# A change to a kernel

A Trainium2 kernel in Tile. Each change is traced through the code before it is run; then its result is given, and at the end why.

## The inputs

From the reference program:

~~~python
D_MODEL = 1024
BATCH = 1
SEQ = 256
DEPTH = 2
GRID_W = 64
CTX_LEN = 256
D_MIX = D_MODEL
F_GROUPS = 4
F_GROUP_DIM = 64
F_WIDTH = F_GROUPS * F_GROUP_DIM
MLA_HEADS = 8
QK_NOPE_DIM = 64
QK_ROPE_DIM = 32
V_HEAD_DIM = 64
MLA_WIDTH = MLA_HEADS * V_HEAD_DIM
Q_LORA_RANK = 256
KV_LORA_RANK = 128
CONV_WIDTH = D_MIX - F_WIDTH - MLA_WIDTH
CONV_KERNEL = 31
D_IN = F_WIDTH + Q_LORA_RANK + KV_LORA_RANK + QK_ROPE_DIM + 2 * CONV_WIDTH
SPLITS = (F_WIDTH,
          F_WIDTH + Q_LORA_RANK,
          F_WIDTH + Q_LORA_RANK + KV_LORA_RANK,
          F_WIDTH + Q_LORA_RANK + KV_LORA_RANK + QK_ROPE_DIM)
D_FF = 4 * D_MODEL
N_MOD = 6
ROPE_BASE = 10000.0
ROPE_AXIS_DIM = QK_ROPE_DIM // 2
ATTN_SCALE = (QK_NOPE_DIM + QK_ROPE_DIM) ** -0.5
Q_BLOCK = 128
EPS = 1e-6
DEPTH_2 = 1
N_BRANCH = 3
MIX_W = D_MODEL // 2
RWKV_HEAD = 64
RWKV_HEADS = MIX_W // RWKV_HEAD
RWKV_DECAY_RANK = 64
RWKV_A_RANK = 64
RWKV_G_RANK = 128
RWKV_GN_EPS = RWKV_HEAD * 1e-5
S5_GROUP = 16
def setup_inputs(seed=0):
    out = dict(first_inputs(seed))
    for name, value in second_inputs(seed + 1).items():
        if name != "x":
            out[name + "_2"] = value
    return out
def setup_inputs(seed=0):
    import zlib
    import numpy as np
    out = dict(_drawn_inputs(seed))
    spreads = {}
    factors = {'norm1_g': 3.886,
     'q_norm_g': 8.0,
     'kv_norm_g': 8.0,
     'b_dw': 8.0,
     'conv_ln_g': 4.95,
     'conv_ln_b': 8.0,
     'norm_mix_2': 3.165,
     'rw_w_up_2': 2.75,
     'rw_a0_2': 5.663,
     'rw_k_k_2': 64.0,
     'rw_k_a_2': 7.025,
     'rw_ln_w_2': 37.313,
     'rw_ln_b_2': 41.993,
     's5_a_re_2': 64.0,
     's5_a_im_2': 38.024,
     's5_b_re_2': 52.368,
     's5_b_im_2': 54.104,
     's5_c_re_2': 54.04,
     's5_c_im_2': 52.2,
     's5_log_step_2': 42.744,
     's5_b_glu_2': 64.0,
     'gla_norm_2': 7.646,
     'norm_mem_2': 8.0,
     'norm_xattn_2': 8.0,
     'norm_ffn_2': 17.091,
     'ffn_conv_b_2': 17.455,
     'norm_final_2': 7.968}
    for name, (base, spread) in spreads.items():
        noise = np.random.default_rng([zlib.crc32(name.encode()), seed]).standard_normal(out[name].shape)
        drawn = base * np.exp(spread * noise) if base else spread * noise
        out[name] = __import__('jax').numpy.asarray(drawn.astype(out[name].dtype))
    for name, factor in factors.items():
        out[name] = (out[name] * factor).astype(out[name].dtype)
    return out
~~~

## The kernel

This version passes the check below. Parts that the changes do not touch are left out, as marked.

~~~python
from contextlib import ExitStack
import numpy as np
import concourse.bacc as bacc
import concourse.bass as bass
import concourse.tile as tile
from concourse import mybir
from concourse.bass_utils import run_bass_kernel_spmd
F32 = mybir.dt.float32
F32R = mybir.dt.float32r
U32 = mybir.dt.uint32
AF = mybir.ActivationFunctionType
ALU = mybir.AluOpType
AX = mybir.AxisListType
PSUM = bass.MemoryType.PSUM
P = 128
T = 256
D = 1024
KD = D // P
HEADS = 8
DECAY = float(np.exp(-0.5))
def pack_w(w, kt, mc):
    m = w.shape[1]
    return np.ascontiguousarray(
        w.reshape(kt, P, m // mc, mc).transpose(2, 1, 0, 3).reshape(m // mc, P, kt * mc)
    )
def cols(v):
    return v.reshape(-1, P).T
def feat(a):
    return a.T.reshape(-1, P, a.shape[0]).transpose(1, 0, 2)
def constants():
# ... lines 31 to 38 left out
    for g in range(2):
        s = slice(g * 64, g * 64 + 64)
        bd[s, 0, s] = np.cos(a64) / 128.0
        bd[s, 1, s] = np.sin(a64) / 128.0
# ... lines 43 to 47 left out
    inv = (10000.0 ** (-np.arange(0, 16, 2, dtype=np.float32) / 16)).astype(np.float32)
    row = (n // 64).astype(np.float32)
    col = (n % 64).astype(np.float32)
    ang = np.concatenate([row[:, None] * inv, col[:, None] * inv], axis=-1).astype(np.float64)
# ... lines 52 to 90 left out
C_OFF, C_ARR, C_LEN = constants()
# ... lines 92 to 117 left out
W_OUT_CHUNK = 256
# ... lines 119 to 187 left out
class Prog:
    def __init__(self, nc, tc, a, voff, es, dump=None):
        self.nc, self.tc, self.a, self.voff, self.es = nc, tc, a, voff, es
        self.n = 0
        self.dump_to = dump
        pool = es.enter_context(tc.tile_pool(name="const", bufs=1))
        self.cp = pool
        self.cst = {"a": pool.tile([P, C_LEN["a"]], F32, name="cst_a")}
        nvec = sum(n for _, n in voff.values())
        self.vec = pool.tile([P, nvec], F32, name="vec")
        self.wp = es.enter_context(tc.tile_pool(name="wp", bufs=1))
        self.ps = es.enter_context(tc.tile_pool(name="ps", bufs=1, space=PSUM))
        self.sm = es.enter_context(tc.tile_pool(name="sm", bufs=8))
        self.x2 = [pool.tile([P, T], F32, name=f"x2_{m}") for m in range(KD)]
    def nm(self, s):
        self.n += 1
        return f"{s}_{self.n}"
    def c(self, name):
        p, o, n = C_OFF[name]
        return self.cst[p][:, o:o + n]
    def load_cst(self, part, pool):
        self.cst[part] = pool.tile([P, C_LEN[part]], F32, name="cst_" + part)
        o = sum(C_LEN[q] for q in C_LEN if q < part)
        self.nc.sync.dma_start(self.cst[part], self.a["cst"][:, o:o + C_LEN[part]])
    def v(self, name):
        o, n = self.voff[name]
        return self.vec[:, o:o + n]
    def eps(self, k):
        return self.c("eps")[:, k:k + 1]
    def mark(self, label):
        pass
    def dump(self, name, ap):
        if self.dump_to is not None and name in self.dump_to:
            self.nc.sync.dma_start(self.a[name], ap)
    def psum(self, tag="mm", bufs=3):
        return self.ps.tile([P, 512], F32, tag=tag, bufs=bufs, name=self.nm(tag))
    RAW, HL = 3, 3
    def raw(self, src, f):
        w = self.wp.tile([P, 2048], F32, tag="raw", bufs=self.RAW, name=self.nm("raw"))
        self.nc.sync.dma_start(w[:, :f], src)
        return w
    def wsplit(self, src, kt, mc):
        nc = self.nc
        w = self.raw(src, kt * mc)
        kh = max(1, 1024 // mc)
        parts = []
        for k0 in range(0, kt, kh):
            s, e = k0 * mc, min(kt, k0 + kh) * mc
            h = self.wp.tile([P, 1024], F32R, tag="wh", bufs=self.HL, name=self.nm("wh"))
            l = self.wp.tile([P, 1024], F32R, tag="wl", bufs=self.HL, name=self.nm("wl"))
            nc.scalar.copy(h[:, :e - s], w[:, s:e])
            nc.vector.tensor_sub(l[:, :e - s], w[:, s:e], h[:, :e - s].bitcast(F32))
            parts.append((h, l))
        def block(k, c, n=P):
            h, l = parts[k // kh]
            o = (k % kh) * mc + c
            return h[:, o:o + n], l[:, o:o + n]
        return block
    def split(self, src, hi, lo):
        self.nc.scalar.copy(hi, src)
        self.nc.vector.tensor_sub(lo, src, hi.bitcast(F32))
    def mm3(self, out, lh, ll, rh, rl, start, stop):
        mm = self.nc.tensor.matmul
        mm(out, lh, rh, start=start, stop=False)
        mm(out, lh, rl, start=False, stop=False)
        mm(out, ll, rh, start=False, stop=stop)
    def linear(self, w, kt, mc, rhs, n, evac, chunks=None, m0=0, lead=False):
        chunks = range(w.shape[0]) if chunks is None else chunks
        m = m0
        for ci in chunks:
            wb = self.wsplit(w[ci], kt, mc)
            if lead and ci == chunks[0]:
                nj = mc // P
                nn = [n(m + j) if callable(n) else n for j in range(nj)]
                pss = [self.psum() for _ in range(nj)]
                for k in range(kt):
                    rh, rl = rhs[k]
                    for j, ps in enumerate(pss):
                        self.mm3(ps[:, :nn[j]], *wb(k, j * P), rh[:, :nn[j]], rl[:, :nn[j]], k == 0, k == kt - 1)
                for ps in pss:
                    evac(m, ps)
                    m += 1
                continue
            for j in range(mc // P):
                nn = n(m) if callable(n) else n
                ps = self.psum()
                for k in range(kt):
                    rh, rl = rhs[k]
                    self.mm3(ps[:, :nn], *wb(k, j * P), rh[:, :nn], rl[:, :nn], k == 0, k == kt - 1)
                evac(m, ps)
                m += 1
    def rstd(self, tiles, n, dim, eps, ones="ones", out=None):
        nc = self.nc
        sqs = []
        for t in tiles:
            sq = self.tmp(n, "sq")
            nc.scalar.activation(sq, t, AF.Square)
            if len(tiles) > 2 and len(sqs) == 1 and t is not tiles[-1]:
                nc.gpsimd.tensor_add(sqs[0], sqs[0], sq)
            else:
                sqs.append(sq)
        ps = self.psum("ax")
        for k, sq in enumerate(sqs):
            nc.tensor.matmul(ps[:, :n], self.c(ones), sq, start=k == 0, stop=k == len(sqs) - 1)
        r = out if out is not None else self.tmp(n, "rstd")
        nc.scalar.activation(r, ps[:, :n], AF.Ln, bias=self.eps(eps), scale=1.0 / dim)
        nc.scalar.activation(r, r, AF.Exp, scale=-0.5)
        return r
    def stt(self, out, in0, s, in1, op0=ALU.mult, op1=ALU.mult):
        self.nc.vector.scalar_tensor_tensor(out, in0, s, in1, op0=op0, op1=op1)
    def tmp(self, n, name="tmp"):
        return self.tp.tile([P, self.NT], F32, tag="tmp", bufs=self.NTMP, name=self.nm(name))[:, :n]
    def hlt(self, n, name="hl"):
        return self.ap.tile([P, 2, n], F32R, tag="hl", bufs=self.NHL, name=self.nm(name))
    def hl(self, n, name="hl"):
        t = self.hlt(n, name)
        return t[:, 0, :], t[:, 1, :]
    def modulation(self, l):
        nc = self.nc
        mod = self.mods[l]
        w = self.a[f"w_mod{l}"]
        for r in range(3):
            self.mark(f"mod{l}")
            ps = self.psum("ax")
            for k in range(KD):
                raw = self.raw(w[r, k], 2048)
                for g in range(4):
                    nc.tensor.matmul(ps[32 * g:32 * g + 32, :], self.cs[:, k, :], raw[:, g * 512:g * 512 + 512],
                                     start=k == 0, stop=k == KD - 1, tile_position=(0, 32 * g))
                if k < KD - 1:
                    yield
                    self.mark(f"mod{l}")
            row = self.tmp(512, "mrow")
            nc.scalar.copy(row, ps)
            pt = self.psum("ax")
            for b in range(4):
                nc.tensor.transpose(pt[:, b * P:b * P + P], row[:, b * P:b * P + P], self.c("ident"))
            bm = self.v(f"b_mod{l}")[:, 16 * r:16 * r + 16].rearrange("p (g b) -> p b g", g=4)
            pv = pt.rearrange("p (b g e) -> p b g e", b=4, g=4)
            for i in range(2):
                nc.vector.tensor_add(
                    mod[:, i, 16 * r:16 * r + 16].rearrange("p (g b) -> p b g", g=4), pv[:, :, :, i], bm)
            yield
    def fill(self, n):
        for _ in range(n):
            while self.filler:
                try:
                    next(self.filler[0])
                    break
                except StopIteration:
                    self.filler.pop(0)
        self.mark("after_fill")
    def scale1(self, mod, chunk, g, name):
        s1 = self.cp.tile([P, 2, KD], F32, name=name)
        for i in range(2):
            self.stt(s1[:, i, :], mod[:, i, 8 * chunk:8 * chunk + 8], 1.0, g, ALU.add, ALU.mult)
        return s1
    def norm_mod(self, mod, s1, shift, streams):
        nc = self.nc
        n = T * len(streams)
        r = self.rstd([t[:, :n] for t in self.x], n, D, 0)
        out = []
        for k in range(KD):
            hi, lo = self.hl(512)
            t = self.tmp(n)
            for i in streams:
                s = slice(i * T, i * T + T)
                sh = mod[:, i, 8 * shift + k:8 * shift + k + 1]
                self.stt(t[:, s], self.x[k][:, s], s1[:, i, k:k + 1], r[:, s])
                nc.scalar.activation(hi[:, s], t[:, s], AF.Identity, bias=sh)
                self.stt(lo[:, s], t[:, s], sh, hi[:, s].bitcast(F32), ALU.add, ALU.subtract)
            out.append((hi, lo))
        return out
    def resid(self, mod, gate, streams):
        def evac(m, ps):
            for i in streams:
                s = slice(i * T, i * T + T)
                self.stt(self.x[m][:, s], ps[:, s], mod[:, i, 8 * gate + m:8 * gate + m + 1], self.x[m][:, s],
                         ALU.mult, ALU.add)
        return evac
    def softmax_T(self, ps, n, scale, ptp, q):
        nc = self.nc
        mx = self.sm.tile([P, 1], F32, tag="mx", name=self.nm("mx"))
        nc.vector.reduce_max(mx, ps[:, :n], axis=AX.X, negate=True)
        mb = self.sm.tile([P, 1], F32, tag="mb", name=self.nm("mb"))
        nc.vector.tensor_scalar_mul(mb, mx, scale)
        p = self.tmp(512, "prob")
        s = self.sm.tile([P, 1], F32, tag="sum", name=self.nm("sum"))
        nc.scalar.activation(p[:, :n], ps[:, :n], AF.Exp, bias=mb, scale=scale, accum_out=s)
        rc = self.sm.tile([P, 1], F32, tag="rc", name=self.nm("rc"))
        nc.vector.reciprocal(rc, s)
        nc.scalar.activation(p[:, :n], p[:, :n], AF.Copy, scale=rc)
        for kt in range(n // P):
            nc.tensor.transpose(ptp(kt)[:, q * P:q * P + P], p[:, kt * P:kt * P + P], self.c("ident"))
    def layer(self, l):
        nc = self.nc
        a = self.a
        last = l == 1
        streams = (0,) if last else (0, 1)
        n = T * len(streams)
        mod = self.mods[l]
        s1 = self.scale1(mod, 1, self.v(f"norm1_g{l}"), f"s1_{l}")
        self.mark(f"L{l}.norm1")
        h = self.norm_mod(mod, s1, 0, (0, 1))
        self.dump(f"h{l}", h[0][0].bitcast(F32))
        self.mark(f"L{l}.in")
# ... lines 394 to 396 left out
        u = [self.tp.tile([P, 2, 286], F32, tag=f"u{j}", name=self.nm("u"), bufs=1) for j in range(2)]
# ... lines 398 to 402 left out
        def rotate(ps):
            tm = self.tmp(T, "rope")
            t2 = self.tmp(T, "rope")
            nc.vector.tensor_mul(tm[64:96, :], ps[96:128, :T], rope[96:128, :])
            nc.vector.tensor_mul(t2[64:96, :], ps[64:96, :T], rope[64:96, :])
            nc.vector.tensor_add(ps[64:96, :T], t2[64:96, :], tm[64:96, :])
        def ev_in(m, ps):
            if m == 0:
                nc.scalar.copy(ckv, ps)
            elif m == 1:
                rotate(ps)
                self.split(ps[64:96, :], kr[64:96, 0, :], kr[64:96, 1, :])
            elif m in (2, 3):
                nc.scalar.copy(cq[m - 2][:, :n], ps[:, :n])
            elif m in (4, 6):
                g = self.tmp(512, "glu")
                nc.scalar.activation(g[:, :n], ps[:, :n], AF.Sigmoid)
                state["g"] = g
            elif m in (5, 7):
                t = u[(m - 5) // 2]
                nc.vector.tensor_mul(t[:, :len(streams), 15:271], ps[:, :n].rearrange("p (s t) -> p s t", t=T),
                                     state["g"][:, :n].rearrange("p (s t) -> p s t", t=T))
            else:
                nc.scalar.copy(zf[m - 8][:, :n], ps[:, :n])
        self.linear(a[f"w_in{l}"], KD, 256, h, lambda m: 512 if m < 2 else n, ev_in, lead=True)
        self.fill(4)
        self.mark(f"L{l}.kv")
        r = self.rstd([ckv], 512, 128, 0)
        t = self.tmp(512)
        ckvn = self.hl(512)
        self.stt(t, ckv, self.v(f"kv_norm_g{l}"), r)
        self.split(t, *ckvn)
        r = self.rstd([c_[:, :n] for c_ in cq], n, 256, 0)
        cqn = []
        for j in range(2):
            t = self.tmp(512)
            self.stt(t[:, :n], cq[j][:, :n], self.v(f"q_norm_g{l}")[:, j:j + 1], r)
            hi, lo = self.hl(512)
            self.split(t[:, :n], hi[:, :n], lo[:, :n])
            cqn.append((hi, lo))
        wkv = self.wsplit(a[f"w_ukv{l}"][0], 1, 1024)
        vt = []
        for tt in range(4):
            ps = self.psum()
            s = slice(tt * P, tt * P + P)
            self.mm3(ps, ckvn[0][:, s], ckvn[1][:, s], *wkv(0, 512, 512), True, True)
            v = self.hl(512)
            self.split(ps, *v)
            vt.append(v)
        self.mark(f"L{l}.fourier")
        ab = []
        for tt in range(n // P):
            ps = self.psum("ax")
            for j in range(2):
                nc.tensor.matmul(ps[:, j * T:j * T + T], zf[j][:, tt * P:tt * P + P], self.c("dft_c"),
                                 start=True, stop=True)
            t = self.tmp(512, "ab")
            nc.scalar.copy(t, ps)
            ab.append(t)
        yf = []
        for j in range(2):
            ps = self.psum("ax")
            for s in range(len(streams)):
                for m in range(2):
                    t = ab[2 * s + m]
                    o = ps[:, s * T:s * T + T]
                    nc.tensor.matmul(o, t[:, j * T:j * T + P], self.c("dft_pc")[:, m * T:m * T + T],
                                     start=m == 0, stop=False)
                    nc.tensor.matmul(o, t[:, j * T + P:j * T + T], self.c("dft_ps")[:, m * T:m * T + T],
                                     start=False, stop=m == 1)
            hi, lo = self.hl(512)
            self.split(ps[:, :n], hi[:, :n], lo[:, :n])
            yf.append((hi, lo))
        cat = [None] * 8
        def to_cat(at):
            def evac(m, ps):
                hi, lo = self.hl(512)
                self.split(ps[:, :n], hi[:, :n], lo[:, :n])
                cat[at + m] = (hi, lo)
            return evac
        self.linear(a[f"w_fourier{l}"], 2, 256, yf, n, to_cat(0))
        self.mark(f"L{l}.attn")
        pair_w = {}
        for pr in range(4):
            if pr % 2 == 0:
                pair_w["q"] = self.wsplit(a[f"w_uq{l}"][pr // 2], 2, 512)
            wq = pair_w["q"]
            qs, ks = [], []
            for e in range(2):
                hd = 2 * pr + e
                ps = self.psum()
                for k in range(2):
                    self.mm3(ps[:, :n], *wq(k, (hd % 4) * P), cqn[k][0][:, :n], cqn[k][1][:, :n], k == 0, k == 1)
                rotate(ps)
                q = self.hlt(512, "q")
                self.split(ps[0:96, :n], q[0:96, 0, :n], q[0:96, 1, :n])
                qs.append(q)
            ps = self.psum()
            self.mm3(ps, *wkv(0, pr * P), ckvn[0], ckvn[1], True, True)
            for e in range(2):
                kt_ = self.hlt(512, "k")
                self.split(ps[64 * e:64 * e + 64, :], kt_[0:64, 0, :], kt_[0:64, 1, :])
                nc.gpsimd.tensor_scalar(kt_[64:96, :, :], kr[64:96, :, :].bitcast(F32), 1.0, None, op0=ALU.mult)
                ks.append(kt_)
            ahi, alo = self.hl(512)
            for e in range(2):
                hd = 2 * pr + e
                q, kk = qs[e], ks[e]
                po = self.psum()
                for si in streams:
                    k0 = 0 if si == 0 else 2
                    nk = 4 - k0
                    pts = [self.psum("ax") for _ in range(nk // 2)]
                    def ptp(kt, pts=pts):
                        return pts[kt // 2][:, (kt % 2) * T:(kt % 2) * T + T]
                    for qt in range(2):
                        sc = self.psum("sc", 2)
                        s = slice(si * T + qt * P, si * T + qt * P + P)
                        self.mm3(sc[:, :nk * P], q[0:96, 0, s], q[0:96, 1, s], kk[0:96, 0, k0 * P:],
                                 kk[0:96, 1, k0 * P:], True, True)
                        self.softmax_T(sc, nk * P, 96.0 ** -0.5, ptp, qt)
                    for b in range(nk // 2):
                        ph, pl = self.hl(512, "pt")
                        self.split(pts[b], ph, pl)
                        for kt in range(2):
                            vh, vl = vt[k0 + 2 * b + kt]
                            s = slice(hd * 64, hd * 64 + 64)
                            f = slice(kt * T, kt * T + T)
                            self.mm3(po[0:64, si * T:si * T + T], vh[:, s], vl[:, s], ph[:, f], pl[:, f],
                                     b == 0 and kt == 0, b == nk // 2 - 1 and kt == 1)
                o = slice(64 * e, 64 * e + 64)
                self.split(po[0:64, :n], ahi[o, :n], alo[o, :n])
            cat[2 + pr] = (ahi, alo)
            self.fill(9)
        self.mark(f"L{l}.conv")
        ns = len(streams)
        acc = []
        for j in range(2):
            w = self.v(f"w_dw{l}")[:, 31 * j:31 * j + 31]
            ac = self.tmp(512, f"acc{j}")
            av = ac[:, :n].rearrange("p (s t) -> p s t", t=T)
            nc.vector.tensor_scalar(av, u[j][:, :ns, 0:T], w[:, 0:1], self.v(f"b_dw{l}")[:, j:j + 1],
                                    op0=ALU.mult, op1=ALU.add)
            for k in range(1, 31):
                self.stt(av, u[j][:, :ns, k:k + T], w[:, k:k + 1], av, ALU.mult, ALU.add)
            acc.append(ac)
        ps = self.psum("ax")
        for j in range(2):
            nc.tensor.matmul(ps[:, :n], self.c("ones"), acc[j][:, :n], start=j == 0, stop=j == 1)
        for j in range(2):
            self.stt(acc[j][:, :n], ps[:, :n], -1.0 / 256, acc[j][:, :n], ALU.mult, ALU.add)
        r = self.rstd([t[:, :n] for t in acc], n, 256, 0)
        cv = []
        for j in range(2):
            self.stt(acc[j][:, :n], acc[j][:, :n], self.v(f"conv_ln_g{l}")[:, j:j + 1], r)
            nc.scalar.activation(acc[j][:, :n], acc[j][:, :n], AF.Silu, bias=self.v(f"conv_ln_b{l}")[:, j:j + 1])
            hi, lo = self.hl(512)
            self.split(acc[j][:, :n], hi[:, :n], lo[:, :n])
            cv.append((hi, lo))
        self.linear(a[f"w_pw2{l}"], 2, 256, cv, n, to_cat(6))
        for k in range(8):
            self.dump(f"cat{l}_{k}", cat[k][0].bitcast(F32))
        self.mark(f"L{l}.wo")
        self.linear(a[f"w_o{l}"], KD, 256, cat, n, self.resid(mod, 2, streams))
        self.mark(f"L{l}.norm2")
        s2 = self.scale1(mod, 4, self.v(f"norm2_g{l}"), f"s2_{l}")
        h = self.norm_mod(mod, s2, 3, streams)
        self.mark(f"L{l}.mlp")
        hid = {}
        def ev_mlp(m, ps):
            t = self.tmp(512)
            nc.scalar.activation(t[:, :n], ps[:, :n], AF.Relu)
            self.stt(t[:, :n], ps[:, :n], 0.0, t[:, :n], ALU.max, ALU.mult)
            hi, lo = self.hl(512)
            self.split(t[:, :n], hi[:, :n], lo[:, :n])
            hid[m] = (hi, lo)
        def up(qd):
            self.linear(a[f"w_mlp1{l}"], KD, 256, h, n, ev_mlp, range(4 * qd, 4 * qd + 4), 8 * qd, lead=qd == 0)
        def down(qd):
            self.linear(a[f"w_mlp2{l}"], KD, 256, [hid[8 * qd + k] for k in range(8)], n,
                        self.resid(mod, 5, streams), range(4 * qd, 4 * qd + 4))
        up(0)
        for qd in range(4):
# ... lines 586 to 588 left out
        for k in range(8):
            self.dump(f"xl{l}_{k}", self.x[k])
    def block1(self):
        nc = self.nc
        a = self.a
        with ExitStack() as es:
            self.NHL, self.NTMP, self.NT = 20, 12, 512
            self.ap = es.enter_context(self.tc.tile_pool(name="a1", bufs=1))
            self.tp = es.enter_context(self.tc.tile_pool(name="t1", bufs=1))
            self.x = [self.ap.tile([P, 2 * T], F32, name=f"x{m}", bufs=1) for m in range(KD)]
            for m in range(KD):
                nc.sync.dma_start(self.x[m], a["xc"][:, m, :])
            self.load_cst("b", self.tp)
            cc = self.v("cc").rearrange("p (k i) -> p k i", i=2)
            self.cs = self.cp.tile([P, KD, 32], F32, name="cs")
            nc.vector.memset(self.cs, 0.0)
            nc.scalar.activation(self.cs[:, :, 0:2], cc, AF.Silu)
            self.mods = [self.cp.tile([P, 2, 48], F32, name=f"mod{l}") for l in range(2)]
            self.filler = [self.modulation(l) for l in range(2)]
            self.fill(8)
            for l in range(2):
                self.layer(l)
            self.mark("final1")
            n = T
            r = self.rstd([t[:, :n] for t in self.x], n, D, 0)
            for k in range(KD):
                self.stt(self.x2[k], self.x[k][:, :n], self.v("final_norm_g")[:, k:k + 1], r)
    def norm2(self, src, g, n=T):
        r = self.rstd(src, n, D, 0)
        out = []
        for k in range(len(src)):
            hi, lo = self.hl(n)
            t = self.tmp(n)
            self.stt(t, src[k], g[:, k:k + 1], r)
            self.split(t, hi, lo)
            out.append((hi, lo))
        return out
    def resid2(self, m, ps):
        self.nc.vector.tensor_add(self.x2[m], ps[:, :T], self.x2[m])
    def rwkv(self, h):
        nc = self.nc
        mm = nc.tensor.matmul
        a = self.a
        cp = self.rp
        A3 = "p (c t) -> p c t"
        def f1(name):
            return cp.tile([P, T], F32, tag="f1", bufs=22, name=self.nm("rw_" + name))
        self.mark("rw.in")
        mu = self.v("rw_mu")
        wup = cp.tile([P, 512], F32, name="rw_up")
        nc.sync.dma_start(wup, a["rw_up"])
        gup = cp.tile([P, 512], F32, name="rw_gup")
        nc.sync.dma_start(gup, a["rw_gup"])
        sh = {}
        def ev(m, ps):
            i = {0: 12, 1: 13}.get(m, m - 2)
            t = f1(f"rw{i}")
            one = self.sm.tile([P, 1], F32, tag="mu1", name=self.nm("mu1"))
            nc.vector.tensor_scalar(one, mu[:, i:i + 1], -1.0, 1.0, op0=ALU.mult, op1=ALU.add)
            nc.scalar.activation(t, ps[:, :T], AF.Copy, scale=one)
            self.stt(t[:, 1:T], ps[:, 0:T - 1], mu[:, i:i + 1], t[:, 1:T], ALU.mult, ALU.add)
            sh[i] = t
        self.linear(a["w2_rw"], KD, 256, h, T, ev)
# ... lines 652 to 658 left out
        E = cp.tile([P, 4, 4, 65], F32, name="rw_E")
        nc.gpsimd.memset(E[:, :, :, 0:1], 1.0)
        AR = [cp.tile([P, 4, 2, 64], F32, name=f"rw_AR{j}") for j in range(4)]
        B, K, G = [], [], []
        bonus = []
        Tk = [cp.tile([P, 2, 512], F32, name=f"rw_tok{q}") for q in range(3)]
        for j in range(4):
# ... lines 666 to 699 left out
            one = self.sm.tile([P, 1], F32, tag="mu1", name=self.nm("ka1"))
# ... lines 701 to 722 left out
        def hp(hd):
            return slice(64 * (hd % 2), 64 * (hd % 2) + 64)
        def cc_(c):
            return slice(64 * (c % 2), 64 * (c % 2) + 64)
        def bc(name, lo=0, n=8):
            return self.c(name)[:, lo:lo + 64].unsqueeze(1).to_broadcast([P, n, 64])
        H3 = "p (h t) -> p h t"
        self.mark("rw.mat")
        U, MG = [], []
        for par in range(2):
            hr = slice(64 * par, 64 * par + 64)
            L = self.tmp(512, "L")
# ... lines 735 to 742 left out
            tms, u0 = cp.tile([P, 512], F32, name=f"rw_T{par}"), cp.tile([P, 512], F32, name=f"rw_U{par}")
# ... lines 744 to 747 left out
            gm, hm, m_ = (cp.tile([P, 8, 64], F32, name=f"rw_{q}{par}") for q in ("gm", "hm", "mm"))
# ... lines 749 to 766 left out
                def prod(lhs, rhs):
                    p_ = self.psum("ax")
                    for q in range(8):
                        for cc in range(2):
                            f = slice(q * 64, q * 64 + 64)
                            mm(p_[cc_(cc), f], lhs[cc_(cc), f], rhs[cc_(cc), f], start=True, stop=True)
                    return p_
# ... lines 774 to 785 left out
        Sp = [cp.tile([P, 4, 2, 64], F32, name=f"rw_S{q}") for q in range(2)]
        for q in range(2):
            nc.gpsimd.memset(Sp[q], 0.0)
        Y = [f1(f"y{j}") for j in range(4)]
# ... lines 790 to 853 left out
    def s5_tables(self):
        nc = self.nc
        cp = self.rp
        V = nc.vector
        def t16(name):
            return cp.tile([P, 16], F32, name="s5_" + name)
# ... lines 860 to 862 left out
        tmp = t16("tmp")
# ... lines 864 to 898 left out
        back = cp.tile([P, 2, 16, 64], F32, name="s5_back")
        fwd = cp.tile([P, 2, 16, 64], F32, name="s5_fwd")
# ... lines 901 to 904 left out
        pr, pi = t16("pr0"), t16("pi0")
# ... lines 906 to 929 left out
    def s5(self, u, tabs):
        nc = self.nc
        V = nc.vector
        cp = self.rp
# ... lines 934 to 937 left out
        for n in ("re", "im"):
            t = cp.tile([P, 4, P], F32, name=f"s5_b{n}")
            nc.sync.dma_start(t, self.a[f"s5_b_{n}"])
            bw.append(t)
            t = cp.tile([P, 16, 32], F32, name=f"s5_c{n}")
            nc.sync.dma_start(t, self.a[f"s5_c_{n}"])
            cw.append(t)
        cn = cp.tile([P, 16, 32], F32, name="s5_cimn")
        nc.gpsimd.tensor_scalar(cn, cw[1], -1.0, None, op0=ALU.mult)
        out = []
        for jj in range(4):
            z = cp.tile([P, 2, 4, T], F32, tag="s5_z", bufs=1, name=self.nm("s5_z"))
# ... lines 950 to 966 left out
            for c in range(4):
# ... lines 968 to 974 left out
                if c < 3:
                    init = self.sm.tile([P, 2, 4], F32, tag="s5i", name=self.nm("s5i"))
                    tm = self.sm.tile([P, 2, 4], F32, tag="s5it", name=self.nm("s5it"))
# ... lines 978 to 1001 left out
            y = cp.tile([P, T], F32, name=f"s5_y{jj}")
# ... lines 1003 to 1012 left out
        def ev(m, ps):
            g = self.tmp(T)
            nc.scalar.activation(g, ps[:, :T], AF.Sigmoid, bias=self.v("s5_b_glu")[:, m:m + 1])
            V.tensor_mul(g, g, out[m])
            self.dump(f"y_s5{m}", g)
            hi, lo = self.hl(T)
            self.split(g, hi, lo)
            res[m] = (hi, lo)
        self.linear(self.a["w2_glu"], 4, 512, ys, T, ev)
        return res
    def gla(self, h):
        nc = self.nc
        V = nc.vector
        mm = nc.tensor.matmul
        a = self.a
        cp = self.rp
        self.mark("gla.in")
        gku = cp.tile([P, T], F32, name="gk_up")
        nc.sync.dma_start(gku, a["gk_up"])
        gkd = cp.tile([P, T], F32, name="gla_gkd")
        qk = [cp.tile([P, T], F32, name=f"gla_qk{m}") for m in range(4)]
        go = [cp.tile([P, T], F32, name=f"gla_go{m}") for m in range(4)]
# ... lines 1035 to 1044 left out
        vt = []
        for tau in range(2):
            t = cp.tile([P, 512], F32, name=f"gla_v{tau}")
# ... lines 1048 to 1064 left out
        cs = cp.tile([P, 2, 4, 64], F32, name="gla_cs")
# ... lines 1066 to 1068 left out
        eb = cp.tile([P, 2, 4, 64], F32, name="gla_eb")
# ... lines 1070 to 1078 left out
        for i in range(2):
            t = cp.tile([P, T], F32, name=f"gla_qd{i}")
            self.stt(t, qk[i], 0.125, eb[:, i].rearrange("p c t -> p (c t)"))
            qd.append(t)
            t = cp.tile([P, T], F32, name=f"gla_ki{i}")
# ... lines 1084 to 1088 left out
        pt = self.psum("ax")
# ... lines 1090 to 1093 left out
        kt = cp.tile([P, 2, T], F32, name="gla_kt")
        nc.scalar.copy(kt, pt.rearrange("p (a b) -> p a b", a=2))
        def hp(hd):
            return slice(64 * (hd % 2), 64 * (hd % 2) + 64)
        def cc_(c):
            return slice(64 * (c % 2), 64 * (c % 2) + 64)
        self.mark("gla.core")
        at = cp.tile([P, 2, 4, P], F32, name="gla_att")
# ... lines 1102 to 1116 left out
        S = [None]
        for c in range(3):
# ... lines 1119 to 1123 left out
            Sn = cp.tile([P, 4, P], F32, name=f"gla_S{c}")
# ... lines 1125 to 1133 left out
        for hd in range(4):
# ... lines 1135 to 1153 left out
    def mixer2(self):
        nc = self.nc
        a = self.a
        with ExitStack() as es:
            self.mark("b2.norm")
            h = self.norm2(self.x2, self.v("norm_mix"))
            self.load_cst("c", self.tp)
            with self.tc.tile_pool(name="rw", bufs=1) as self.rp:
                y_rw = self.rwkv(h)
            mgp = es.enter_context(self.tc.tile_pool(name="mgp", bufs=1))
            merged = [mgp.tile([P, T], F32, name=f"mg{m}") for m in range(KD)]
            def merge(b, y, first):
                self.mark(f"merge{b}")
                gt = {}
                def evg(m, ps):
                    t = mgp.tile([P, T], F32, tag="gate", bufs=4, name=self.nm("gate"))
                    nc.scalar.activation(t, ps[:, :T], AF.Sigmoid)
                    gt[m] = t
                def evb(m, ps):
                    if first:
                        nc.vector.tensor_mul(merged[m], ps[:, :T], gt[m])
                    else:
                        nc.vector.tensor_mul(gt[m], ps[:, :T], gt[m])
                        nc.vector.tensor_add(merged[m], merged[m], gt[m])
                for q in range(2):
                    self.linear(a["w2_gate"], KD, 256, h, T, evg, range(4 * b + 2 * q, 4 * b + 2 * q + 2), 4 * q)
                    self.linear(a["w2_br"], 4, 512, y, T, evb, range(2 * b + q, 2 * b + q + 1), 4 * q)
            merge(0, y_rw, True)
            with self.tc.tile_pool(name="gl", bufs=1) as self.rp:
                y_gla = self.gla(h)
            merge(2, y_gla, False)
            self.rp = es.enter_context(self.tc.tile_pool(name="s5", bufs=1))
            tabs = self.s5_tables()
            self.mark("s5.in")
            u = [self.rp.tile([P, T], F32, name=f"s5_u{m}") for m in range(4)]
            self.linear(a["w2_s5"], KD, 256, h, T, lambda m, ps: nc.scalar.copy(u[m], ps[:, :T]))
            merge(1, self.s5(u, tabs), False)
            self.mark("b2.out")
            ms = []
            for m in range(KD):
                hi, lo = self.hl(T)
                self.split(merged[m], hi, lo)
                ms.append((hi, lo))
            self.linear(a["w2_out"], KD, 256, ms, T, self.resid2)
            for k in range(8):
                self.dump(f"x2a_{k}", self.x2[k])
    def xattn(self):
# ... lines 1201 to 1203 left out
        mem = self.tp.tile([P, KD, T], F32, name="mem", bufs=1)
# ... lines 1205 to 1207 left out
        def evk(m, ps):
            kT[m] = self.hl(T)
            self.split(ps[:, :T], *kT[m])
        self.linear(a["wk"], KD, 256, mn, T, evk)
        vt = [[None] * 4 for _ in range(2)]
# ... lines 1213 to 1229 left out
        def evq(m, ps):
            qT[m] = self.hl(T)
            self.split(ps[:, :T], *qT[m])
# ... lines 1233 to 1235 left out
        for hd in range(4):
            pts = self.psum("ax")
            for qt in range(2):
                sc = self.psum("sc", 2)
                s = slice(qt * P, qt * P + P)
                for k in range(2):
                    q, kk = qT[2 * hd + k], kT[2 * hd + k]
                    self.mm3(sc[:, :T], q[0][:, s], q[1][:, s], kk[0], kk[1], k == 0, k == 1)
                self.softmax_T(sc, T, 256.0 ** -0.5, lambda kt: pts[:, kt * T:kt * T + T], qt)
            pt = []
            for kt in range(2):
                t = self.hl(T)
                self.split(pts[:, kt * T:kt * T + T], *t)
                pt.append(t)
            for dt in range(2):
                po = self.psum()
                for kt in range(2):
                    v = vt[kt][hd]
                    s = slice(dt * P, dt * P + P)
                    self.mm3(po[:, :T], v[0][:, s], v[1][:, s], *pt[kt], kt == 0, kt == 1)
                t = self.hl(T)
                self.split(po[:, :T], *t)
                oT.append(t)
        self.mark("xa.wo")
        self.linear(a["wo"], KD, 256, oT, T, self.resid2)
        for k in range(8):
            self.dump(f"x2b_{k}", self.x2[k])
    def ffn(self):
        nc = self.nc
        a = self.a
        self.mark("ffn.norm")
        h = self.norm2(self.x2, self.v("norm_ffn"))
        cw = self.v("ffn_conv").rearrange("p (m k) -> p m k", k=3)
        hid = [None] * 22
        st = {}
        def ev(m, ps):
            i = (m % 2) * 22 + m // 2
            t = self.tmp(T, "fu")
            nc.scalar.activation(t, ps[:, :T], AF.Identity, scale=cw[:, i, 2:3], bias=self.v("ffn_conv_b")[:, i:i + 1])
            self.stt(t[:, 1:], ps[:, 0:T - 1], cw[:, i, 1:2], t[:, 1:], ALU.mult, ALU.add)
            self.stt(t[:, 2:], ps[:, 0:T - 2], cw[:, i, 0:1], t[:, 2:], ALU.mult, ALU.add)
            if m % 2 == 0:
                nc.scalar.activation(t, t, AF.Silu)
                st["g"] = t
            else:
                nc.vector.tensor_mul(t, t, st["g"])
                hid[m // 2] = self.hl(T)
                self.split(t, *hid[m // 2])
        self.mark("ffn.up")
        self.linear(a["w_up"], KD, 256, h, T, ev)
        self.mark("ffn.down")
        for q in range(2):
            self.linear(a["w_down"], 11, 128, hid[11 * q:11 * q + 11], T, self.resid2, range(8 * q, 8 * q + 8))
    def block2(self):
        with ExitStack() as es:
            self.NHL, self.NTMP, self.NT = 20, 8, 512
            with self.tc.tile_pool(name="a2", bufs=1) as self.ap, self.tc.tile_pool(name="t2", bufs=1) as self.tp:
                self.mixer2()
            self.NHL, self.NTMP = 36, 10
            self.ap = es.enter_context(self.tc.tile_pool(name="a3", bufs=1))
            self.tp = es.enter_context(self.tc.tile_pool(name="t3", bufs=1))
            self.xattn()
            self.ffn()
            self.mark("final2")
            r = self.rstd(self.x2, T, D, 0)
            for k in range(KD):
                self.stt(self.x2[k], self.x2[k], self.v("norm_final")[:, k:k + 1], r)
    def load(self):
        nc = self.nc
        nc.sync.dma_start(self.vec, self.a["vec"])
        self.load_cst("a", self.cp)
def program(nc, tc, a, out, voff, parts=("1", "2"), dump=None):
    with ExitStack() as es:
        g = Prog(nc, tc, a, voff, es, dump)
        g.load()
        if "1" in parts:
            g.block1()
        else:
            for m in range(KD):
                nc.sync.dma_start(g.x2[m], a["xc"][:, m, :T])
        if "2" in parts:
            g.block2()
        for m in range(KD):
            nc.sync.dma_start(out[:, m, :], g.x2[m])
def kernel(**inputs):
    i = {k: np.asarray(v) for k, v in inputs.items()}
# ... lines 1322 to 1324 left out
    for k, v in arrays.items():
        aps[k] = nc.dram_tensor(k, v.shape, F32, kind="ExternalInput").ap()
    out = nc.dram_tensor("out_0_dram", (P, KD, T), F32, kind="ExternalOutput").ap()
    with tile.TileContext(nc) as tc:
        program(nc, tc, aps, out, voff)
    r = run_bass_kernel_spmd(nc, [arrays], core_ids=[0])
# ... lines 1331 to 1333 left out
~~~

## The check

Each version is built for the chip and then run in the instruction-level simulator with its race detector on. The run must end, and the outputs must be finite and agree with the reference within bounds. A version can fail by a data race, a semaphore race, a deadlock, NaN or inf, wrong values, a read of memory that it has not written, or a refusal by the build. The simulator fills memory that was never written with NaN and refuses most reads of bytes that still belong to an earlier tile. Tile gives a tile its slot at its first write; tiles of one tag take their slots in the order in which the code first writes them, while other ready work may be reordered; a deadlock over slots is found when the kernel is built.

## Change 1, to the kernel above

~~~diff
--- before.py
+++ after.py
@@ -1,4 +1,4 @@
-from contextlib import ExitStack
+from contextlib import ExitStack, contextmanager
 import numpy as np
 import concourse.bacc as bacc
 import concourse.bass as bass
@@ -198,7 +198,6 @@
         self.wp = es.enter_context(tc.tile_pool(name="wp", bufs=1))
         self.ps = es.enter_context(tc.tile_pool(name="ps", bufs=1, space=PSUM))
         self.sm = es.enter_context(tc.tile_pool(name="sm", bufs=8))
-        self.x2 = [pool.tile([P, T], F32, name=f"x2_{m}") for m in range(KD)]
     def nm(self, s):
         self.n += 1
         return f"{s}_{self.n}"
@@ -214,8 +213,15 @@
         return self.vec[:, o:o + n]
     def eps(self, k):
         return self.c("eps")[:, k:k + 1]
+    phase = ""
     def mark(self, label):
-        pass
+        self.phase = label
+    @contextmanager
+    def temps(self, name, nhl, ntmp, nt):
+        self.NHL, self.NTMP, self.NT = nhl, ntmp, nt
+        with self.tc.tile_pool(name="a" + name, bufs=1, reuse_waits="tile") as self.ap:
+            with self.tc.tile_pool(name="t" + name, bufs=1, reuse_waits="tile") as self.tp:
+                yield
     def dump(self, name, ap):
         if self.dump_to is not None and name in self.dump_to:
             self.nc.sync.dma_start(self.a[name], ap)
@@ -317,7 +323,7 @@
                 if k < KD - 1:
                     yield
                     self.mark(f"mod{l}")
-            row = self.tmp(512, "mrow")
+            row = self.cp.tile([P, 512], F32, tag="mrow", name=self.nm("mrow"))
             nc.scalar.copy(row, ps)
             pt = self.psum("ax")
             for b in range(4):
@@ -329,6 +335,7 @@
                     mod[:, i, 16 * r:16 * r + 16].rearrange("p (g b) -> p b g", g=4), pv[:, :, :, i], bm)
             yield
     def fill(self, n):
+        ph = self.phase
         for _ in range(n):
             while self.filler:
                 try:
@@ -336,7 +343,7 @@
                     break
                 except StopIteration:
                     self.filler.pop(0)
-        self.mark("after_fill")
+        self.mark(ph)
     def scale1(self, mod, chunk, g, name):
         s1 = self.cp.tile([P, 2, KD], F32, name=name)
         for i in range(2):
@@ -380,6 +387,12 @@
         for kt in range(n // P):
             nc.tensor.transpose(ptp(kt)[:, q * P:q * P + P], p[:, kt * P:kt * P + P], self.c("ident"))
     def layer(self, l):
+        with self.temps(f"m{l}", 15, 24, 512):
+            self.load_cst("b", self.tp)
+            self.mixer(l)
+        with self.temps(f"f{l}", 24, 8, 512):
+            self.mlp(l)
+    def mixer(self, l):
         nc = self.nc
         a = self.a
         last = l == 1
@@ -446,8 +459,8 @@
             ps = self.psum()
             s = slice(tt * P, tt * P + P)
             self.mm3(ps, ckvn[0][:, s], ckvn[1][:, s], *wkv(0, 512, 512), True, True)
-            v = self.hl(512)
-            self.split(ps, *v)
+            v = self.tmp(512, "v")
+            nc.scalar.copy(v, ps)
             vt.append(v)
         self.mark(f"L{l}.fourier")
         ab = []
@@ -482,6 +495,23 @@
             return evac
         self.linear(a[f"w_fourier{l}"], 2, 256, yf, n, to_cat(0))
         self.mark(f"L{l}.attn")
+        ns = len(streams)
+        acc = [self.tmp(512, f"acc{j}") for j in range(2)]
+        def taps():
+            for j in range(2):
+                w = self.v(f"w_dw{l}")[:, 31 * j:31 * j + 31]
+                av = acc[j][:, :n].rearrange("p (s t) -> p s t", t=T)
+                nc.vector.tensor_scalar(av, u[j][:, :ns, 0:T], w[:, 0:1], self.v(f"b_dw{l}")[:, j:j + 1],
+                                        op0=ALU.mult, op1=ALU.add)
+                yield 1
+                for k in range(1, 31):
+                    self.stt(av, u[j][:, :ns, k:k + T], w[:, k:k + 1], av, ALU.mult, ALU.add)
+                    yield 1
+        tap = taps()
+        def conv(k):
+            for _ in range(k):
+                if next(tap, 0) == 0:
+                    break
         pair_w = {}
         for pr in range(4):
             if pr % 2 == 0:
@@ -504,14 +534,13 @@
                 self.split(ps[64 * e:64 * e + 64, :], kt_[0:64, 0, :], kt_[0:64, 1, :])
                 nc.gpsimd.tensor_scalar(kt_[64:96, :, :], kr[64:96, :, :].bitcast(F32), 1.0, None, op0=ALU.mult)
                 ks.append(kt_)
-            ahi, alo = self.hl(512)
-            for e in range(2):
-                hd = 2 * pr + e
-                q, kk = qs[e], ks[e]
-                po = self.psum()
-                for si in streams:
-                    k0 = 0 if si == 0 else 2
-                    nk = 4 - k0
+            po = self.psum()
+            for si in streams:
+                k0 = 0 if si == 0 else 2
+                nk = 4 - k0
+                pt = []
+                for e in range(2):
+                    q, kk = qs[e], ks[e]
                     pts = [self.psum("ax") for _ in range(nk // 2)]
                     def ptp(kt, pts=pts):
                         return pts[kt // 2][:, (kt % 2) * T:(kt % 2) * T + T]
@@ -521,31 +550,25 @@
                         self.mm3(sc[:, :nk * P], q[0:96, 0, s], q[0:96, 1, s], kk[0:96, 0, k0 * P:],
                                  kk[0:96, 1, k0 * P:], True, True)
                         self.softmax_T(sc, nk * P, 96.0 ** -0.5, ptp, qt)
+                    pt.append([])
                     for b in range(nk // 2):
-                        ph, pl = self.hl(512, "pt")
-                        self.split(pts[b], ph, pl)
-                        for kt in range(2):
-                            vh, vl = vt[k0 + 2 * b + kt]
-                            s = slice(hd * 64, hd * 64 + 64)
-                            f = slice(kt * T, kt * T + T)
-                            self.mm3(po[0:64, si * T:si * T + T], vh[:, s], vl[:, s], ph[:, f], pl[:, f],
-                                     b == 0 and kt == 0, b == nk // 2 - 1 and kt == 1)
-                o = slice(64 * e, 64 * e + 64)
-                self.split(po[0:64, :n], ahi[o, :n], alo[o, :n])
-            cat[2 + pr] = (ahi, alo)
-            self.fill(9)
+                        t = self.tmp(512, "pt")
+                        nc.scalar.copy(t, pts[b])
+                        pt[e].append(t)
+                for kt in range(nk):
+                    f = slice(kt % 2 * T, kt % 2 * T + T)
+                    for e in range(2):
+                        hd = 2 * pr + e
+                        nc.tensor.matmul(po[64 * e:64 * e + 64, si * T:si * T + T], vt[k0 + kt][:, hd * 64:hd * 64 + 64],
+                                         pt[e][kt // 2][:, f], start=kt == 0, stop=kt == nk - 1,
+                                         tile_position=(0, 64 * e))
+                conv(4)
+                self.fill(4 if last else 3)
+            hi, lo = self.hl(512)
+            self.split(po[:, :n], hi[:, :n], lo[:, :n])
+            cat[2 + pr] = (hi, lo)
         self.mark(f"L{l}.conv")
-        ns = len(streams)
-        acc = []
-        for j in range(2):
-            w = self.v(f"w_dw{l}")[:, 31 * j:31 * j + 31]
-            ac = self.tmp(512, f"acc{j}")
-            av = ac[:, :n].rearrange("p (s t) -> p s t", t=T)
-            nc.vector.tensor_scalar(av, u[j][:, :ns, 0:T], w[:, 0:1], self.v(f"b_dw{l}")[:, j:j + 1],
-                                    op0=ALU.mult, op1=ALU.add)
-            for k in range(1, 31):
-                self.stt(av, u[j][:, :ns, k:k + T], w[:, k:k + 1], av, ALU.mult, ALU.add)
-            acc.append(ac)
+        conv(99)
         ps = self.psum("ax")
         for j in range(2):
             nc.tensor.matmul(ps[:, :n], self.c("ones"), acc[j][:, :n], start=j == 0, stop=j == 1)
@@ -564,6 +587,12 @@
             self.dump(f"cat{l}_{k}", cat[k][0].bitcast(F32))
         self.mark(f"L{l}.wo")
         self.linear(a[f"w_o{l}"], KD, 256, cat, n, self.resid(mod, 2, streams))
+    def mlp(self, l):
+        nc = self.nc
+        a = self.a
+        mod = self.mods[l]
+        streams = (0,) if l == 1 else (0, 1)
+        n = T * len(streams)
         self.mark(f"L{l}.norm2")
         s2 = self.scale1(mod, 4, self.v(f"norm2_g{l}"), f"s2_{l}")
         h = self.norm_mod(mod, s2, 3, streams)
@@ -592,13 +621,10 @@
         nc = self.nc
         a = self.a
         with ExitStack() as es:
-            self.NHL, self.NTMP, self.NT = 20, 12, 512
-            self.ap = es.enter_context(self.tc.tile_pool(name="a1", bufs=1))
-            self.tp = es.enter_context(self.tc.tile_pool(name="t1", bufs=1))
-            self.x = [self.ap.tile([P, 2 * T], F32, name=f"x{m}", bufs=1) for m in range(KD)]
+            xp = es.enter_context(self.tc.tile_pool(name="x1", bufs=1, side="right"))
+            self.x = [xp.tile([P, 2 * T], F32, name=f"x{m}") for m in range(KD)]
             for m in range(KD):
                 nc.sync.dma_start(self.x[m], a["xc"][:, m, :])
-            self.load_cst("b", self.tp)
             cc = self.v("cc").rearrange("p (k i) -> p k i", i=2)
             self.cs = self.cp.tile([P, KD, 32], F32, name="cs")
             nc.vector.memset(self.cs, 0.0)
@@ -609,10 +635,12 @@
             for l in range(2):
                 self.layer(l)
             self.mark("final1")
-            n = T
-            r = self.rstd([t[:, :n] for t in self.x], n, D, 0)
-            for k in range(KD):
-                self.stt(self.x2[k], self.x[k][:, :n], self.v("final_norm_g")[:, k:k + 1], r)
+            self.x2p = self.es.enter_context(self.tc.tile_pool(name="x2", bufs=1, reuse_waits="tile"))
+            self.x2 = [self.x2p.tile([P, T], F32, name=f"x2_{m}") for m in range(KD)]
+            with self.temps("fin", 1, 6, 256):
+                r = self.rstd([t[:, :T] for t in self.x], T, D, 0)
+                for k in range(KD):
+                    self.stt(self.x2[k], self.x[k][:, :T], self.v("final_norm_g")[:, k:k + 1], r)
     def norm2(self, src, g, n=T):
         r = self.rstd(src, n, D, 0)
         out = []
@@ -1288,12 +1316,9 @@
             self.linear(a["w_down"], 11, 128, hid[11 * q:11 * q + 11], T, self.resid2, range(8 * q, 8 * q + 8))
     def block2(self):
         with ExitStack() as es:
-            self.NHL, self.NTMP, self.NT = 20, 8, 512
-            with self.tc.tile_pool(name="a2", bufs=1) as self.ap, self.tc.tile_pool(name="t2", bufs=1) as self.tp:
+            with self.temps("mix", 20, 8, 512):
                 self.mixer2()
-            self.NHL, self.NTMP = 36, 10
-            self.ap = es.enter_context(self.tc.tile_pool(name="a3", bufs=1))
-            self.tp = es.enter_context(self.tc.tile_pool(name="t3", bufs=1))
+            es.enter_context(self.temps("xa", 36, 10, 512))
             self.xattn()
             self.ffn()
             self.mark("final2")
@@ -1311,6 +1336,8 @@
         if "1" in parts:
             g.block1()
         else:
+            g.x2p = es.enter_context(tc.tile_pool(name="x2", bufs=1))
+            g.x2 = [g.x2p.tile([P, T], F32, name=f"x2_{m}") for m in range(KD)]
             for m in range(KD):
                 nc.sync.dma_start(g.x2[m], a["xc"][:, m, :T])
         if "2" in parts:
~~~

### Trace

1. The hunks in the diff's order.
 - The import adds `contextmanager`.
 - `x2` (8 tiles of 1024 B) leaves the `const` pool.
 - `mark` stores a label. The new `temps` opens pools `a…` and `t…` and sets `NHL`, `NTMP`, `NT`.
 - The `row` of `modulation` moves from tag `tmp` to tag `mrow` in `self.cp`.
 - `fill` restores the label.
 - `layer` becomes `mixer` (hl 15, tmp 24) and `mlp` (hl 24, tmp 8), with `cst_b` loaded per layer.
 - `vt` becomes an fp32 `tmp` tile instead of an hl pair.
 - The conv taps become the generator `taps`, stepped by `conv(4)`.
 - In attention, one `po` holds both heads. P·V becomes a plain fp32 matmul at column position 64*e. `fill(9)` per pair becomes `fill(3)` or `fill(4)` per stream.
 - `x` moves to the right-side pool `x1`, and `x2` to the pool `x2` opened at `final1`.
 - `block2` uses `temps`, and the `else` branch of `program` makes `x2`.

2. Modulation count: does each reader of `mods` come after its writer?
 - One `r` has 7 inner yields and 1 last yield, so a layer has 24 yields. Step `r` writes columns 16r..16r+15, which are chunks 2r and 2r+1.
 - `fill(8)` before layer 0 completes chunks 0 and 1, which `s1_0` and shift 0 read.
 - Layer 0 adds `fill(4)` and 4 pairs × 2 streams × 3 = 24, total 36. `resid(mod, 2, …)` needs 16 and the MLP needs 24.
 - Layer 1 needs 32 at norm1, and 36 are done. It adds 4 + 4×1×4 = 20, total 56, against 48 needed before `w_o`.
 - Every read follows its write in code even with no fill in the left-out lines.

3. Does the suspended generator keep anything in a closed pool? At 36 steps layer 1's r=1 is stopped after k=3, holding its `ax` bank across the MLP and the pool changes. `ps` is in `self.ps`, `raw` in `wp`, `cs` and `mod` in `cp`, and now `row` in `cp`. The transposes use `c("ident")`, which block 2 also uses after `cst_b` is gone, so it is not in part b. Nothing in `a…` or `t…` is held.

4. PSUM slots: `mm` 3, `ax` 3, `sc` 2, making 8 banks.
 - In attention the suspended modulation holds one `ax`, and head e=0 with nk=4 takes two. `nc.scalar.copy(t, pts[b])` frees those before e=1 writes its own.
 - `po` is first written after both heads' copies and needs one `mm`. The earlier `mm` tiles end in a split.
 - At the end of an `r`, `ps` is copied to `row` before `pt` is first written, so no circular wait appears.

5. Accumulation in `po`.
 - For si=0, kt=0, e=0 writes partitions 0..63, columns 0..255, with start, then e=1 writes partitions 64..127 with start. In the Trainium skill's PSUM page, `first_mm` clears bits over the bank only in the quadrants written. Here these are quadrants 0-1 and 2-3, so neither start harms the other.
 - kt=1, 2 accumulate, and kt=3 stops.
 - For si=1, the start clears bits over the whole bank in those quadrants, but the si=0 sums are complete and their data stays. Columns 256..511 are then overwritten at kt=0 and added to at kt=1.
 - Layer 1 writes only columns 0..255 and splits `po[:, :n]` with n=256.

6. Are the operands legal? lhsT is `vt[...][:, hd*64:hd*64+64]`, 128 × 64 fp32. rhs is `pt[e][kt // 2][:, f]`, 128 × 256 fp32. The output starts at partition 64*e and `tile_position=(0, 64 * e)` agrees with it. Both heads share one row tile and differ in column tile, which may access one bank together. `modulation` already runs fp32 matmuls with column positions 0..96.

7. Indices.
 - The old V tile was `k0 + 2*b + kt`, the new one is `k0 + kt` with kt over 0..nk-1. For si=1, kt=1: V tile 3, P tile 0, columns 256..511, as before.
 - `kt % 2 * T` parses as (kt%2)*T. `pts[b]` is filled fully: two key tiles × two query tiles.
 - The heads of pair `pr` land at partitions 0..63 and 64..127 of `cat[2 + pr]`, as `ahi[o]` did.
 - fp32 V and P replace the three-term products, so accuracy does not fall.

8. hl slots in the mixer (15). `h` takes 8, freed after `w_in`. Then `ckvn` 1, `cqn` 2, `yf` 2 (freed after `w_fourier`), `cat` 0-1. In pair 3: 3 + 2 + 3 finished pairs + 2 q + 2 k + `kr` 1 = 13, and the new cat makes 14. Conv has 6 cat + 2 cv, then 2 more. The count stays under 15.

9. tmp slots in the mixer (24). Attention holds vt 4, acc 2, pt 4, prob 1 or 2, rope 2, about 14. Even if the five unseen tiles `ckv`, `cq`, `zf` were of this tag it would be 19. Fourier holds 4 + 4 `ab`. `acc` tiles are made early but first written by `taps`. Layer 0 takes 8×4 = 32 taps, so acc[1] starts at tap 32; layer 1 takes 16. `conv(99)` finishes all 62 before the `ones` matmul reads `acc`, and `next(tap, 0)` returns 0 only at the end.

10. MLP slots. `h` 8 plus two quarters of `hid`, 16, is 24 in the worst order of the left-out lines 586-588, which equals NHL. tmp 8: `rstd` keeps the first `sq` and streams the rest, then r and one t. The `fin` scope has 6 tiles of width 256, `rstd` needs about 4, and its `ap` pool receives no tile.

11. Space.
 - Mixer against the old block 1: hl −5×4096 = −20480, tmp +12×2048 = +24576, `x2` −8192, `mrow` +2048. Net −2048, so it fits wherever the old one did. In tmp the MLP drops far below the mixer; its hl rises to 24, and without `cst_b` and `u` the whole is somewhat below.
 - Block 2 keeps its tile counts and `x2`, and gains only `mrow`, 2048 B. Its peak is in `rwkv`: wp 48 KiB, hl 20×2 KiB, tmp 16 KiB, x2 8 KiB, printed rw tiles about 74 KiB, about 186 KiB before constants and left-out tiles. The total cannot be formed, and the growth is small.

12. Pool order. `x1` is on the right side. `x2` enters `self.es` after the layer pools closed and outlives block 1. Closing `x1` afterwards leaves the left stack in order. The `xa` scope closes before `x2`. `program` reads `g.x2` inside `es`. Both `x` and `x2` are open while the final norm runs.

13. Reload and reuse. `cst_b` is loaded at the head of each mixer scope, before `rope` and `dft_*` are read; the name is repeated but in different pools. `u` was already a new tile per layer, so its pads must be written per layer (partly left out). `reuse_waits="tile"` narrows the waits on reused bytes; the printed lines show no untracked access for it to miss.

14. Weighing. No certain fault was found. The riskiest new access is the interleaved start of two heads in one `po` bank, closed by `po[64 * e:64 * e + 64, …]` keeping them in separate quadrants. What remains is the 2 KiB in block 2 and the behaviour of `reuse_waits` and `side`. The forecast is a pass.

Verdict before the run: it passes the check (chance of passing: 77 in 100).

### Result

The version passed the check.

## Why change 1 passed

A near version read memory that it had not written, or went out of bounds:

~~~text
RuntimeError: Attempt to read data for sbuf tensor mod1_95 (id: 18) accessed memory that's uninitialized
~~~

From that version to this one:

~~~diff
--- before.py
+++ after.py
@@ -564,5 +564,5 @@
                                          tile_position=(0, 64 * e))
                 conv(4)
-                self.fill(4 if last else 2)
+                self.fill(4 if last else 3)
             hi, lo = self.hl(512)
             self.split(po[:, :n], hi[:, :n], lo[:, :n])
~~~

The order of the modulation steps could most easily have broken. `modulation` needs 8 steps for each `r` and 24 for each layer. `norm_mod(mod, s1, 0, (0, 1))` and `scale1(mod, 1, …)` in layer 1 read chunks 0 and 1 of `mods[1]`, so 24 + 8 = 32 steps must be traced first. `fill(8)`, `fill(4)` and 4 pairs × 2 streams × 3 make 36, so `self.fill(4 if last else 3)` leaves 4 to spare.

With 2 in that place the count is 8 + 4 + 16 = 28. Layer 1 has then run only 4 of its 8 steps for `r` = 0, and the two `nc.vector.tensor_add` that write `mod[:, i, 0:16]` are not yet traced when the reads are. The message names `mod1_95` as uninitialized, which fits. Tile orders a read only behind writes traced before it, so a writer traced later cannot feed it.

The deciding rule, that the code must write a tile before it reads it, comes from the message and the check's text. The message does not name the reading instruction; `scale1` of layer 1 is the likely one, as its read comes first.

The trace in hindsight. Step 2 decided it: "Layer 1 needs 32 at norm1, and 36 are done". The near version's 28 falls short of that 32. Step 2 has one false number: "against 48 needed before `w_o`". Chunk 2 lies in `r` = 1, so `w_o` needs 24 + 16 = 40; the MLP needs 48. The 56 steps cover both.

Step 14 named the `po` bank as the riskiest access, while the near version failed in the count of step 2. Step 11's "somewhat below" for the MLP, step 10's 24 hl slots and step 13's view of `u` and `reuse_waits` rested on left-out lines or unknown builder behaviour. The result settles space, slots and pool options for the build and simulator; a chip was not run.

To carry over. When generator steps that write a tile are spread over a loop whose trip count changes, add up the steps traced before each reader, for each layer, and compare them with the step that writes the columns it reads.
